# A change to a kernel

A Trainium2 kernel in raw Bass for eight cores. Each change is traced through the code before it is run; then its result is given, and at the end why.

## The inputs

From the reference program:

~~~python
D_MODEL = 1024
BATCH = 32
SEQ = 2048
DEPTH = 1
CHUNK = 64
RET_HEADS = 4
RET_HEAD_DIM = 128
RET_WIDTH = RET_HEADS * RET_HEAD_DIM
ROPE_BASE = 10000.0
SG_BLOCK = 128
SG_GROUPS = 4
SG_DIM = 128
SG_WIDTH = SG_GROUPS * SG_DIM
MIX_WIDTH = RET_WIDTH + SG_WIDTH
IN_SPLITS = (RET_WIDTH, RET_WIDTH, RET_WIDTH, RET_WIDTH, SG_WIDTH, SG_WIDTH)
IN_WIDTH = sum(IN_SPLITS)
D_FF = 4 * D_MODEL
PLE_DIM = 256
EPS = 1e-6
kernel_name = "hybrid_retention_gmlp_streaming_layer"
def setup_inputs(seed: int = 0) -> dict:
    key = jax.random.key(seed)
    ks = jax.random.split(key, 20)
    f32 = jnp.float32
    nrm = lambda k, shape, scale: jax.random.normal(k, shape, f32) * scale
    gain = lambda k, shape: 1.0 + 0.01 * jax.random.normal(k, shape, f32)
    return {
        "x": jax.random.normal(ks[0], (BATCH, SEQ, D_MODEL), f32),
        "p": jax.random.normal(ks[1], (DEPTH, BATCH, SEQ, PLE_DIM), f32),
        "g_mix": gain(ks[2], (DEPTH, D_MODEL)),
        "w_in": nrm(ks[3], (DEPTH, D_MODEL, IN_WIDTH), D_MODEL ** -0.5),
        "ret_norm_g": gain(ks[4], (DEPTH, RET_WIDTH)),
        "sg_norm_g": gain(ks[5], (DEPTH, SG_WIDTH)),
        "w_s": nrm(ks[6], (DEPTH, SG_GROUPS, SG_BLOCK, SG_BLOCK), SG_BLOCK ** -0.5),
        "b_s": gain(ks[7], (DEPTH, SG_GROUPS, SG_BLOCK)),
        "w_out": nrm(ks[8], (DEPTH, MIX_WIDTH, D_MODEL), MIX_WIDTH ** -0.5),
        "g_ffn": gain(ks[9], (DEPTH, D_MODEL)),
        "w_ff1": nrm(ks[10], (DEPTH, D_MODEL, D_FF), D_MODEL ** -0.5),
        "w_ff2": nrm(ks[11], (DEPTH, D_FF, D_MODEL), D_FF ** -0.5),
        "g_ple": gain(ks[12], (DEPTH, D_MODEL)),
        "w_ple_gate": nrm(ks[13], (DEPTH, D_MODEL, D_MODEL), D_MODEL ** -0.5),
        "w_ple": nrm(ks[14], (DEPTH, PLE_DIM, D_MODEL), PLE_DIM ** -0.5),
        "g_final": gain(ks[15], (D_MODEL,)),
    }
~~~

## The kernel

This version passes the check below. Parts that the changes do not touch are left out, as marked.

~~~python
import contextlib
import heapq
import numpy as np
import concourse.bass as bass
import concourse.mybir as mybir
from concourse.bass_utils import run_bass_kernel_spmd
F32 = mybir.dt.float32
BF16 = mybir.dt.bfloat16
AF = mybir.ActivationFunctionType
ALU = mybir.AluOpType
D = 1024
SEQ = 2048
TT = 512
NB = 4
EPS = 1e-6
N_CORES = 8
SEQ_PER_CORE = 4
TPS = SEQ // TT
# ... lines 19 to 26 left out
for _i in range(2):
    GAIN["wg%d" % _i] = 16
class Buf:
    __slots__ = ("pool", "seq", "slot", "left", "end", "writers", "readers", "ops")
    def __init__(self, pool):
        self.pool = pool
        self.slot = None
        self.left = 0
        self.end = 0.0
        self.writers = {}
        self.readers = {}
class Pool:
    def __init__(self, name, n, ordered=True):
        self.name, self.n, self.ordered = name, n, ordered
        self.next = 0
        self.free = [(0.0, i) for i in range(n)]
        self.bufs = []
        self.window = None
        self.lowest = 0
        self.taken = set()
class Op:
# ... lines 48 to 54 stand in the diff
        self.pools = {}
    def pool(self, name, n, ordered=True):
        self.pools[name] = Pool(name, n, ordered)
    def buf(self, pool):
        b = Buf(pool)
        b.seq = None
        return b
    def add(self, alts, reads=(), writes=(), vt=0.0, dma=None, nbytes=0, lock=(), margin=0.0):
        op = Op()
        op.alts = {e: d for e, (d, f) in alts.items()}
        op.fns = {e: f for e, (d, f) in alts.items()}
        op.eng = op.fn = None
        op.reads, op.writes, op.vt = list(reads), list(writes), vt
        op.dma, op.nbytes, op.lock, op.margin = dma, nbytes, lock, margin
        op.idx = len(self.ops)
        op.users, op.done = [], False
        deps = {}
        bufs = {}
        for b, s in op.reads:
            w = b.writers.get(s)
            if w is not None:
                deps[w.idx] = w
            bufs[id(b)] = b
        for b, s in op.writes:
            w = b.writers.get(s)
            if w is not None:
                deps[w.idx] = w
            for r in b.readers.get(s, ()):
                deps[r.idx] = r
            bufs[id(b)] = b
        for b, s in op.reads:
            b.readers.setdefault(s, []).append(op)
        for b, s in op.writes:
            b.writers[s] = op
            b.readers[s] = []
        deps.pop(op.idx, None)
        op.deps = list(deps.values())
        op.nwait = len(op.deps)
        for d in op.deps:
            d.users.append(op)
        op.bufs = [b for b in bufs.values() if b.pool is not None]
        for b in op.bufs:
            if b.seq is None:
                b.seq = (op.vt, op.idx)
                self.pools[b.pool].bufs.append(b)
            b.left += 1
        self.ops.append(op)
        return op
# ... lines 103 to 216 left out
class Tracker:
# ... lines 218 to 226 left out
        st = self.phys.get(k)
# ... lines 228 to 240 left out
    def add(self, op):
        eng, dma = op.eng, op.dma
# ... lines 243 to 355 left out
MM = 0.2160
MS = 0.056
def t_dve(n, mode=1):
    return (n / mode + 150) / 960.0
def t_act(n):
    return 0.19 + n / 1200.0
T512 = 0.62
A512P = 0.69
P512 = 1.29
TINY = 0.17
TILE = 190.0
KN_NSLOT = dict(ring=5, TG=4, x=15, hT=16, qk=8, v=6, ktok=2, PT=2, y=2, sq=2, pT=1,
                rot=1, rel=3, rsB=4, scr=7, st=14, hl=2, rT=2, psum=8, Sbf=2)
C_GAIN, C_RET, C_SG, C_FIN, C_KD, C_EPSQ, C_DEC, C_W = 0, 24, 28, 32, 40, 44, 48, 52
def build(nseq):
    NT = nseq * TPS
    nc = bass.Bass("TRN2", target_bir_lowering=False, dynamic_dma_scratch_size=64)
    def din(name, shape, dt=F32):
        return nc.dram_tensor(name, list(shape), dt, kind="ExternalInput").ap()
    xT_d = din("xT", [NT, 128, 8, TT])
    pT_d = din("pT", [NT, 128, 2, TT])
# ... lines 377 to 385 left out
    out_d = nc.dram_tensor("out", [NT, 128, 8, TT], F32, kind="ExternalOutput").ap()
# ... lines 387 to 393 left out
    def sb(name, shape, dt):
        return es.enter_context(nc.sbuf_tensor(name, list(shape), dt))
    with es:
        T = {}
# ... lines 398 to 407 left out
        T["pT"] = sb("pTs", [128, N["pT"], 2, TT], BF16)
# ... lines 409 to 411 left out
        T["scr"] = sb("scr", [128, N["scr"], 512], F32)
        T["st"] = sb("st", [128, N["st"], 40], F32)
        T["hl"] = sb("hl", [128, N["hl"], 12], BF16)
        T["rT"] = sb("rT", [12, N["rT"], 128], BF16)
        T["Sbf"] = sb("Sbf", [128, N["Sbf"], 512], BF16)
        wple = sb("wple_s", [128, 2, D], BF16)
        Sst = sb("Sst", [128, 512], F32)
        ident = sb("ident", [128, 128], BF16)
        sel = sb("sel", [12, 512], BF16)
        ones = sb("ones", [128, 1], BF16)
        cs = sb("cs_s", [128, C_W], F32)
# ... lines 423 to 425 left out
        NEGH = sb("NEGH", [128, 4], F32)
        psum = es.enter_context(nc.psum_tensor("ps", [128, 8, 512], F32))
        def ap(b):
            return T[b.pool][:, b.slot]
        def ps(b):
            return psum[:, b.slot, :]
        def psb(b):
            return psum[:, b.slot, :].bitcast(BF16)
        def stc(b, i, n=1):
            return T["st"][:, b.slot, i:i + n]
        C = {}
        def const(name):
            C[name] = g.buf(None)
            return (C[name], 0)
        def c(name):
            return (C[name], 0)
        def csc(i, n=1):
            return cs[:, i:i + n]
        def dma(out, in_, reads, writes, vt, key, nbytes, q="sp", margin=0.0):
            g.add({q: (0.1, lambda e: e.dma_start(out=out(), in_=in_()))}, reads, writes, vt, dma=key, nbytes=nbytes,
# ... lines 446 to 455 stand in the diff
        sI = g.buf("x")
        dma(lambda: ap(sI)[:, 0, 0:128], lambda: ident_d[:, :], [], [(sI, 0)], -98.91, lambda: ("x2", sI.slot), 65536)
        dma(lambda: ap(sI)[0:12, 1, :], lambda: sel_d[:, :], [], [(sI, 1)], -98.91, lambda: ("x3", sI.slot), 16384)
        g.add({"dve": (0.2, lambda e: e.tensor_copy(out=ident[:, :], in_=ap(sI)[:, 0, 0:128]))},
              [(sI, 0)], [const("ident")], V0)
        g.add({"dve": (0.3, lambda e: e.tensor_copy(out=sel[:, :], in_=ap(sI)[0:12, 1, :]))},
              [(sI, 1)], [const("sel")], V0)
        g.add({"pool": (0.3, lambda e: e.memset(NEGH[:, :], -0.5))}, [], [const("NEGH")], V0)
        g.add({"pool": (0.3, lambda e: e.memset(ones[:, :], 1.0))}, [], [const("ones")], V0)
        g.add({"dve": (TINY, lambda e: e.tensor_scalar(out=csc(C_RET, 4), in0=csc(C_RET, 4), scalar1=0.5 * 128.0 ** 0.5, scalar2=None,
                                                      op0=ALU.mult))}, [c("cs")], [const("reth")], V0 + 1)
# ... lines 467 to 469 left out
        dma(lambda: ap(sW).rearrange("p a b -> p (a b)")[:, 0:640], lambda: wm_d[:, :], [], [(sW, 0), (sW, 1)], 14.0,
            lambda: ("x2", sW.slot), 327680)
        g.add({"dve": (0.7, lambda e: e.tensor_tensor(
            out=wsTb[:, :].rearrange("p (g i) -> p g i", g=4),
            in0=ap(sW)[:, 0, :].rearrange("p (g i) -> p g i", g=4),
            in1=ap(sW)[:, 1:2, 0:128].to_broadcast([128, 4, 128]), op=ALU.mult))},
            [(sW, 0), (sW, 1)], [const("wsTb")], 20.0)
        wb_buf = {}
        def UB(b):
            return [(b, k) for k in range(8)]
# ... lines 480 to 485 left out
        def load_unit(name, vt, wbvt=30.0, late=0.0):
# ... lines 487 to 489 left out
            if name not in wb_buf:
                wb_buf[name] = g.buf(None)
                for i in range(4):
# ... lines 493 to 495 left out
                    if name == "v":
                        mu = g.buf("st")
                        v8 = lambda s=s: ap(s).rearrange("p a (h d) -> p (a h) d", h=4)
                        g.add({"dve": (1.25, lambda e, v8=v8, mu=mu: e.reduce_sum(out=stc(mu, 0, 8), in_=v8(),
                                                                                axis=mybir.AxisListType.X))},
                              [(s, 0), (s, 1)], [(mu, 0)], vt + 1)
                        g.add({"dve": (TINY, lambda e, mu=mu: e.tensor_scalar(
                            out=stc(mu, 8, 8), in0=stc(mu, 0, 8), scalar1=1.0 / 128.0, scalar2=None, op0=ALU.mult))},
                            [(mu, 0)], [(mu, 1)], vt + 1)
                        g.add({"pool": (2.45, lambda e, v8=v8, mu=mu: e.tensor_tensor(
                            out=v8(), in0=v8(), in1=stc(mu, 8, 8)[:, :, None].to_broadcast([128, 8, 128]),
                            op=ALU.subtract))},
                            [(mu, 1), (s, 0), (s, 1)], [(s, 0), (s, 1)], vt + 1, lock=("pool",))
                    sc = unit_scale(name, 2 * i)
                    if sc is not None:
                        for j in range(2):
                            kc = 2 * i + j
                            col, cn = unit_scale(name, kc)
                            def o_(kc=kc):
                                return ap(b)[:, kc, :]
                            def i_(s=s, j=j):
                                return ap(s)[:, j, :]
                            g.add(both(512,
# ... lines 519 to 533 stand in the diff
                dma(lambda: ap(b).rearrange("p k n -> p (k n)"), lambda: wb_d[u], [(wb_buf[name], 0)], UB(b),
                    vt, lambda: (ring, b.slot), 1048576)
            return b
        for kc in range(2):
            s = g.buf("x")
            dma(lambda s=s: ap(s).rearrange("p a b -> p (a b)"), lambda kc=kc: wple_d[:, kc, :], [], [(s, 0), (s, 1)],
                TILE * 1.6, lambda s=s: ("xl", s.slot), 524288)
            g.add(both(1024, lambda e, s=s, kc=kc: e.tensor_scalar(
                out=wple[:, kc, :], in0=ap(s).rearrange("p a b -> p (a b)"), scalar1=0.5, scalar2=None, op0=ALU.mult),
                lambda e, s=s, kc=kc: e.activation(out=wple[:, kc, :], in_=ap(s).rearrange("p a b -> p (a b)"),
                                                   func=AF.Copy, scale=0.5)),
                  [(s, 0), (s, 1)], [const("wple%d" % kc)], TILE * 1.6 + 1, lock=("dve",))
        Sst_b = g.buf(None)
        prev = {"Sbf": None}
        def mmgroup(out, lhs, rhs, n, start=0, total=None):
            total = n if total is None else total
# ... lines 550 to 554 left out
            return {"pe": (n * MM, fn)}
        def transposes(outb, srcf, n):
            def fn(e):
                r = None
                for k in range(n):
                    r = e.transpose(out=psb(outb)[:, k * 128:(k + 1) * 128], in_=srcf(k), identity=ident[:, :])
                return r
            return {"pe": (n * MS, fn)}
        X = {}
        def xk(t, k):
            return ap(X[t][k // 2])[:, k % 2, :]
        def xr(t, k):
            return (X[t][k // 2], k % 2)
        def load_x(t, vt):
            X[t] = [g.buf("x") for _ in range(4)]
            for j in range(4):
# ... lines 571 to 612 stand in the diff
                                                              op=ALU.mult))}, [(st, "rs")], [(st, "d")], vt)
                g.add({"dve": (TINY + .02, lambda e: e.tensor_tensor(
                    out=stc(st, 16, 16).rearrange("p (b h) -> p b h", b=4),
                    in0=stc(st, 8, 4)[:, :, None].to_broadcast([128, 4, 4]),
                    in1=csc(C_KD, 4)[:, None, :].to_broadcast([128, 4, 4]), op=ALU.mult))},
                    [(st, "d"), c("cs")], [(st, "r2")], vt)
# ... lines 619 to 655 stand in the diff
        class Cell:
            def __init__(self, v, sc):
                self.v, self.sc = v, sc
            def adv(self, us):
                self.v += us * self.sc
        class Mixer:
            pass
        def m_prep(t, vx, vn):
            m = Mixer()
            m.t, m.tp = t, t % TPS
            load_x(t, vx)
            m.n1 = cast(t, vn)
            m.st, m.rb = norm(t, 0, vn)
            m.A1 = [(m.n1, j) for j in range(4)]
            m.qp = "hT" if t == 1 else "qk"
            m.vp = "hT" if t == 1 else "v"
            m.qk, m.V, m.KT, m.PT, m.GS, m.YR, m.SVN = {}, {}, {}, {}, {}, {}, {}
            return m
        def m_rot(m, vt):
            m.rot = g.buf("x" if m.t == 1 else "rot")
            dma(lambda: ap(m.rot).rearrange("p a b -> p (a b)"), lambda: ROT_d[m.tp].rearrange("p a b -> p (a b)"), [],
                [(m.rot, 0)], vt, lambda: ("xl" if m.t == 1 else "rl", m.rot.slot), 524288)
        def m_qk(m, u, base, vt):
# ... lines 679 to 687 left out
            for h in range(4):
# ... lines 689 to 694 left out
                m1, m2 = g.buf("scr"), g.buf("scr")
# ... lines 696 to 713 left out
                fad = lambda e, m1=m1, m2=m2, o=o: e.tensor_tensor(out=ap(o), in0=ap(m1), in1=ap(m2), op=ALU.add)
                g.add({"pool": (P512, fad), "dve": (0.78, fad)}, [(m1, 0), (m2, 0), (m2, 1)], [(o, 0)], vt.v,
                      lock=("pool", "dve"))
# ... lines 717 to 733 left out
        def m_X2(m, b, vt):
# ... lines 735 to 745 left out
            p2 = g.buf("psum")
# ... lines 747 to 753 left out
            o2 = m.PT[b] = g.buf("PT")
# ... lines 755 to 764 left out
        def m_Y(m, b, vt):
# ... lines 766 to 772 left out
            def pv(e):
                r = None
                for h in range(4):
                    hs = slice(h * 128, (h + 1) * 128)
# ... lines 777 to 781 left out
            if not last:
                bu = g.buf("psum")
                def upd(e):
                    r = None
                    for h in range(4):
                        hs = slice(h * 128, (h + 1) * 128)
# ... lines 788 to 793 left out
                else:
                    fd = lambda e: e.tensor_tensor(
                        out=Sst[:, :].rearrange("p (h d) -> p h d", h=4), in0=Sst[:, :].rearrange("p (h d) -> p h d", h=4),
                        in1=csc(C_DEC, 4)[:, :, None].to_broadcast([128, 4, 128]), op=ALU.mult)
                    g.add({"pool": (P512, fd), "dve": (T512 + .1, fd)}, [(Sst_b, 0), c("cs")], [(Sst_b, 0)], vt.v,
                          lock=("pool", "dve"))
                    g.add({"dve": (T512, lambda e: e.tensor_tensor(out=Sst[:, :], in0=Sst[:, :], in1=ps(bu), op=ALU.add))},
                          [(bu, 0), (Sst_b, 0)], [(Sst_b, 0)], vt.v)
                nb = prev["Sbf"] = g.buf("Sbf")
# ... lines 803 to 807 left out
            def ssq(e):
                r = None
                for h in range(4):
                    hs = slice(h * 128, (h + 1) * 128)
# ... lines 812 to 829 left out
        def m_yT(m, b, vt):
# ... lines 831 to 833 left out
            o_ = lambda: ap(ym)[:, 0:4, b * 128:(b + 1) * 128]
            i_ = lambda: psb(p)[:, 0:512].rearrange("p (k n) -> p k n", k=4)
# ... lines 836 to 838 left out
        def m_ret(m, u, vt):
# ... lines 840 to 842 left out
            for b in range(NB):
# ... lines 844 to 846 left out
                if b + 2 < NB:
# ... lines 848 to 850 left out
                vt.adv(8 * MM)
            m_yT(m, NB - 1, vt)
        def m_sv(m, u, vt):
            for b in range(NB):
                p = tok_mm(m, u, b, vt)
                svg, s3 = g.buf("scr"), g.buf("st")
                g.add({"act": (A512P, lambda e, p=p, svg=svg, b=b: e.activation(
                    out=ap(svg), in_=ps(p), func=AF.Gelu_apprx_tanh, scale=stc(m.st, 4 + b)))},
                      [(p, 0), (m.st, "rs")], [(svg, 0)], vt.v)
                g.add({"dve": (T512, lambda e, s3=s3, svg=svg: e.bn_stats(out=stc(s3, 0, 6), in_=ap(svg)))},
                      [(svg, 0)], [(s3, "s6")], vt.v)
                g.add({"dve": (0.18, lambda e, s3=s3: e.bn_aggr(out=stc(s3, 6, 2), in_=stc(s3, 0, 6)))},
                      [(s3, "s6")], [(s3, "mv")], vt.v)
                g.add({"dve": (TINY, lambda e, s3=s3: e.tensor_scalar(out=stc(s3, 8), in0=stc(s3, 7), scalar1=EPS,
                                                                    scalar2=None, op0=ALU.add))},
                      [(s3, "mv")], [(s3, "a")], vt.v)
# ... lines 867 to 876 stand in the diff
            for k in range(4):
                ks = slice(k * 128, (k + 1) * 128)
                p = g.buf("psum")
                g.add(mmgroup(lambda p=p: ps(p), lambda kc, ks=ks: ap(u)[:, kc, ks],
                              lambda kc: ap(n1)[:, kc, :], 8), UB(u) + m.A1, [(p, 0)], vt.v)
                ug = g.buf("scr")
                g.add({"dve": (T512, lambda e, p=p, ug=ug: e.tensor_tensor(out=ap(ug), in0=ps(p), in1=ap(m.rb), op=ALU.mult))},
                      [(p, 0), (m.rb, 0)], [(ug, 0)], vt.v)
                g.add({"act": (t_act(512), lambda e, ug=ug: e.activation(out=ap(ug), in_=ap(ug), func=AF.Gelu_apprx_tanh))},
                      [(ug, 0)], [(ug, 0)], vt.v)
                vt.adv(8 * MM)
                p2 = g.buf("psum")
                def sg(e, p2=p2, ks=ks):
                    r = None
                    for b in range(NB):
                        r = e.matmul(ps(p2)[:, b * 128:(b + 1) * 128], ap(m.SVN[b])[:, ks], wsTb[:, ks],
                                     start=True, stop=True)
                    return r
                g.add({"pe": (4 * MS, sg)}, [(m.SVN[b], 0) for b in range(NB)] + [c("wsTb")], [(p2, 0)], vt.v)
                s = g.buf("scr")
                g.add({"dve": (T512 + .04, lambda e, k=k, ks=ks, s=s, p2=p2: e.scalar_tensor_tensor(
                    out=ap(s).rearrange("p (b i) -> p b i", b=NB), in0=ps(p2).rearrange("p (b i) -> p b i", b=NB),
# ... lines 899 to 901 left out
                g.add({"pool": (P512, fm), "dve": (T512, fm)}, [(s, 0), (ug, 0)], [(ym, 4 + k)], vt.v,
                      lock=("pool", "dve"))
                vt.adv(4 * MS)
        def m_out(m, us, vt):
            t, ym = m.t, m.ym
            YA = [(ym, i) for i in range(8)]
            for d in range(8):
                u = us[d // 4]
                js = slice((d % 4) * 128, (d % 4 + 1) * 128)
# ... lines 911 to 927 left out
        def f_up(t, u, n, h, vt):
            n2, rb = N2[t]
# ... lines 930 to 939 left out
        def f_down(t, us, dh, h, vt):
            n = len(us)
            fb = [g.buf("psum") for _ in range(4)]
            for fg in range(n):
                u = us[fg]()
                for j in range(4):
                    js = slice(j * 128, (j + 1) * 128)
# ... lines 947 to 962 left out
        def gate(t, v0, span):
            vt = Cell(v0, span / 20.0)
            s = g.buf("x")
            dma(lambda: ap(s).rearrange("p a b -> p (a b)"), lambda: pT_d[t].rearrange("p k n -> p (k n)"), [],
                [(s, 0), (s, 1)], v0 - 35, lambda: ("xl", s.slot), 524288)
            pt = g.buf("pT")
            g.add(both(1024, lambda e: e.tensor_copy(out=ap(pt), in_=ap(s)),
                       lambda e: e.activation(out=ap(pt), in_=ap(s), func=AF.Copy)), [(s, 0), (s, 1)], [(pt, 0)], v0 - 30,
                  lock=("dve",))
            n3 = cast(t, v0 - 10)
            rb = norm(t, 2, v0 - 10)[1]
            A3 = [(n3, j) for j in range(4)]
            us = None
            for d in range(8):
                if d % 4 == 0:
                    u = load_unit("wg%d" % (d // 4), vt.v - 25)
                js = slice((d % 4) * 128, (d % 4 + 1) * 128)
                ds = slice(d * 128, (d + 1) * 128)
                p, p2, gt = g.buf("psum"), g.buf("psum"), g.buf("scr")
                g.add(mmgroup(lambda p=p: ps(p), lambda k, u=u, js=js: ap(u)[:, k, js], lambda k: ap(n3)[:, k, :], 8),
                      UB(u) + A3, [(p, 0)], vt.v)
                g.add({"dve": (T512, lambda e, p=p, gt=gt: e.tensor_tensor(out=ap(gt), in0=ps(p), in1=ap(rb), op=ALU.mult))},
                      [(p, 0), (rb, 0)], [(gt, 0)], vt.v)
                g.add({"act": (t_act(512), lambda e, gt=gt: e.activation(out=ap(gt), in_=ap(gt), func=AF.Tanh, scale=0.5))},
                      [(gt, 0)], [(gt, 0)], vt.v)
                g.add(mmgroup(lambda p2=p2: ps(p2), lambda k, ds=ds: wple[:, k, ds], lambda k: ap(pt)[:, k, :], 2),
                      [(pt, 0), c("wple0"), c("wple1")], [(p2, 0)], vt.v)
                g.add({"dve": (T512, lambda e, p2=p2, gt=gt: e.scalar_tensor_tensor(
                    out=ap(gt), in0=ap(gt), scalar=1.0, in1=ps(p2), op0=ALU.add, op1=ALU.mult))},
                    [(gt, 0), (p2, 0)], [(gt, 0)], vt.v)
                fad = lambda e, gt=gt, d=d: e.tensor_tensor(out=xk(t, d), in0=xk(t, d), in1=ap(gt), op=ALU.add)
                g.add({"pool": (P512, fad), "dve": (0.78, fad)}, [(gt, 0), xr(t, d)], [xr(t, d)], vt.v,
                      lock=("pool", "dve"))
                vt.adv(10 * MM)
            fb = norm(t, 3, vt.v)[1]
            for k in range(8):
                g.add({"dve": (T512 + .04, lambda e, k=k: e.scalar_tensor_tensor(
                    out=xk(t, k), in0=xk(t, k), scalar=csc(C_FIN + k), in1=ap(fb), op0=ALU.mult, op1=ALU.mult))},
                    [xr(t, k), (fb, 0), c("cs")], [xr(t, k)], vt.v, lock=("dve",))
                if k % 2 == 1:
                    j = k // 2
# ... lines 1004 to 1009 stand in the diff
            if t == 3:
                v0 += 70.0
                vt = Cell(v0, 0.6 * TILE / 66.0)
            m = m_prep(t, v0 - 45, v0 - 25)
            m_rot(m, v0 - 20)
            for name, base in (("q", 0), ("k", 4)):
                m_qk(m, load_unit(name, vt.v - 25), base, vt)
            m_v(m, load_unit("v", vt.v - 25), vt)
            m_ret(m, load_unit("g", vt.v - 25), vt)
            m_sv(m, load_unit("sv", vt.v - 25), vt)
            m_u(m, load_unit("u", vt.v - 25), vt)
            m_out(m, [load_unit("o%d" % h, vt.v - 25 + h) for h in range(2)], vt)
        def pair_front():
            vt = Cell(0.0, 1.0)
            LD = 60.0
# ... lines 1025 to 1031 stand in the diff
            m_rot(m1, -69.0)
            m_qk(m1, uq, 0, vt)
            m_qk(m1, uk, 4, vt)
# ... lines 1035 to 1048 stand in the diff
            m_out(m1, uo, vt)
            vt.sc = (2 * TILE - vt.v) / 222.0
            for q in range(4):
                h = {0: {}, 1: {}}
                for n in range(2):
                    u = load_unit("w1_%d" % (2 * q + n), vt.v - LD)
                    for t in (0, 1):
                        f_up(t, u, n, h[t], vt)
                for dh in range(2):
                    u = load_unit("w2_%d_%d" % (dh, q), vt.v - LD)
                    for t in (0, 1):
                        f_down(t, [lambda: u], dh, h[t], vt)
        for t in range(NT):
            if t == 0:
                pair_front()
            elif t >= 2:
                mixer(t)
                ffn(t)
            if t >= 1:
                for s in ((0, 1) if t == 1 else (t,)):
                    v0 = (t + 1 + 0.08) * TILE
                    span = 0.3 * TILE
# ... lines 1071 to 1080 stand in the diff
        build.order = order
        tr = Tracker()
        for op in order:
            tr.add(op)
        tr.finalize()
        final_keys = list(tr.dma_cum)
        sems = {}
        for e in ("pe", "act", "dve", "pool"):
            sems[e] = es.enter_context(nc.semaphore("s_" + e))
        for i, k in enumerate(tr.dma_cum):
            sems[("dma", k)] = es.enter_context(nc.semaphore("d%d" % i))
        for k, v in tr.dma_cum.items():
            assert v < 60000, (k, v)
        with nc.Block() as block:
# ... lines 1095 to 1107 left out
            def _(eobj):
                _emit_engine("sp", eobj, tr, sems)
                for k in final_keys:
                    eobj.wait_ge(sems[("dma", k)], tr.dma_cum[k])
    return nc
def make_in_maps(inputs, n_cores, nseq):
    f32 = np.float32
    cst = _host_consts()
    NT = nseq * TPS
# ... lines 1117 to 1120 left out
    cs = np.concatenate(
# ... lines 1122 to 1130 left out
    wg = np.asarray(inputs["w_ple_gate"], f32)[0]
    col = {"q": 0, "k": 1, "v": 2, "g": 3, "u": 4, "sv": 5}
# ... lines 1133 to 1149 left out
    wple = np.asarray(inputs["w_ple"], f32)[0].reshape(2, 128, D).transpose(1, 0, 2)
# ... lines 1151 to 1162 left out
    for ci in range(n_cores):
        b0 = ci * nseq
        m = dict(shared)
        xs = x[b0:b0 + nseq].reshape(nseq * SEQ, D)
# ... lines 1167 to 1171 left out
def kernel(x, p, g_mix, w_in, ret_norm_g, sg_norm_g, w_s, b_s, w_out, g_ffn,
# ... lines 1173 to 1179 left out
    NT = SEQ_PER_CORE * TPS
# ... lines 1181 to 1183 left out
~~~

## The check

Each version is built for the chip and then run in the instruction-level simulator with its race detector on. The run must end, and the outputs must be finite and agree with the reference within bounds. A version can fail by a data race, a semaphore race, a deadlock, NaN or inf, wrong values, a read of memory that it has not written, or a refusal by the build. The simulator fills memory that was never written with NaN and refuses most reads of bytes that still belong to an earlier tile.

## Change 1, to the kernel above

~~~diff
--- before.py
+++ after.py
@@ -48,7 +48,7 @@
     __slots__ = ("eng", "alts", "fns", "fn", "reads", "writes", "vt", "deps", "users", "nwait", "ready",
                  "bufs", "idx", "dma", "nbytes", "start", "end", "lock", "marked", "key", "val", "waits",
                  "clock", "rank", "done", "margin")
-SEM_LAT = {"pe": 0.30, "act": 0.12, "dve": 0.19, "pool": 0.17, "sp": 0.05}
+SEM_LAT = {"pe": 0.30, "act": 0.12, "dve": 0.19, "pool": 0.17, "sp": 2.0}
 class Graph:
     def __init__(self):
         self.ops = []
@@ -446,10 +446,12 @@
                   margin=margin)
         def cload(name, dst, src, vt, nbytes=65536):
             dma(lambda: dst, lambda: src, [], [const(name)], vt, "c_" + name, nbytes)
-        def both(n, fd, fa=None, mode=2):
+        def both(n, fd, fa=None, mode=2, pool=False):
             a = {"dve": (t_dve(n, mode), fd)}
             if fa is not None:
                 a["act"] = (t_act(n), fa)
+            if pool:
+                a["pool"] = (0.15 + n * 0.0017, fd)
             return a
         V0 = -100.0
         cload("cs", cs[:, :], cs_d[:, :], V0, 24576)
@@ -519,15 +521,15 @@
                                        lambda e, o_=o_, i_=i_, col=col: e.tensor_scalar(
                                            out=o_(), in0=i_(), scalar1=csc(col), scalar2=None, op0=ALU.mult),
                                        lambda e, o_=o_, i_=i_, col=col: e.activation(
-                                           out=o_(), in_=i_(), func=AF.Copy, scale=csc(col))),
-                                  [(s, j), c(cn)], [(b, kc)], vt + 1, lock=("dve",))
+                                           out=o_(), in_=i_(), func=AF.Copy, scale=csc(col)), pool=True),
+                                  [(s, j), c(cn)], [(b, kc)], vt + 1, lock=("dve", "pool"))
                     else:
                         def o2(i=i):
                             return ap(b)[:, 2 * i:2 * i + 2, :]
                         g.add(both(1024,
                                    lambda e, o2=o2, s=s: e.tensor_copy(out=o2(), in_=ap(s)),
-                                   lambda e, o2=o2, s=s: e.activation(out=o2(), in_=ap(s), func=AF.Copy)),
-                              [(s, 0), (s, 1)], [(b, 2 * i), (b, 2 * i + 1)], vt + 1, lock=("dve",))
+                                   lambda e, o2=o2, s=s: e.activation(out=o2(), in_=ap(s), func=AF.Copy), pool=True),
+                              [(s, 0), (s, 1)], [(b, 2 * i), (b, 2 * i + 1)], vt + 1, lock=("dve", "pool"))
                 dma(lambda: wb_d[u], lambda: ap(b).rearrange("p k n -> p (k n)"), UB(b), [(wb_buf[name], 0)],
                     vt + wbvt, lambda: ("ws" + ring, b.slot), 1048576, margin=late)
             else:
@@ -571,42 +573,47 @@
                 dma(lambda b=X[t][j]: ap(b).rearrange("p a b -> p (a b)"),
                     lambda j=j: xT_d[t, :, 2 * j:2 * j + 2, :].rearrange("p a b -> p (a b)"), [],
                     [(X[t][j], 0), (X[t][j], 1)], vt + 0.01 * j, lambda b=X[t][j]: ("xl", b.slot), 524288)
-        def norm(t, which, vt):
+        def norm(t, which, vt, half=None):
+            c0, W = (0, TT) if half is None else (half * 256, 256)
+            nb = W // 128
+            xreg = (lambda j: [(X[t][j], 0), (X[t][j], 1)]) if half is None else (lambda j: [(X[t][j], "h%d" % half)])
             p, st = g.buf("psum"), g.buf("st")
             acc = None
             for j in range(4):
                 s = g.buf("sq")
-                g.add({"act": (t_act(1024), lambda e, s=s, j=j: e.activation(out=ap(s), in_=ap(X[t][j]), func=AF.Square))},
-                      [(X[t][j], 0), (X[t][j], 1)], [(s, 0)], vt)
-                if t < 2 and which < 2:
+                g.add({"act": (t_act(2 * W), lambda e, s=s, j=j: e.activation(
+                    out=ap(s)[:, :, 0:W], in_=ap(X[t][j])[:, :, c0:c0 + W], func=AF.Square))},
+                      xreg(j), [(s, 0)], vt)
+                if (t < 2 and which < 2) or (t == NT - 1 and which >= 2):
                     def psums(e, a=s, j=j):
                         r = None
                         for k in range(2):
-                            for b in range(NB):
+                            for b in range(nb):
                                 r = e.matmul(ps(p)[:, b:b + 1], ap(a)[:, k, b * 128:(b + 1) * 128], ones[:, :],
-                                             start=(j == 0 and k == 0 and b == 0), stop=(j == 3 and k == 1 and b == NB - 1))
+                                             start=(j == 0 and k == 0 and b == 0), stop=(j == 3 and k == 1 and b == nb - 1))
                         return r
-                    g.add({"pe": (0.45, psums)}, [(s, 0), c("ones")], [(p, 0)], vt)
+                    g.add({"pe": (0.055 * 2 * nb, psums)}, [(s, 0), c("ones")], [(p, 0)], vt)
                 elif acc is None:
                     acc = s
                 else:
-                    g.add({"dve": (0.70, lambda e, s=s, a=acc: e.tensor_tensor(out=ap(a), in0=ap(a), in1=ap(s), op=ALU.add))},
+                    g.add({"dve": (0.17 + W * 0.00105, lambda e, s=s, a=acc: e.tensor_tensor(
+                        out=ap(a)[:, :, 0:W], in0=ap(a)[:, :, 0:W], in1=ap(s)[:, :, 0:W], op=ALU.add))},
                           [(s, 0), (acc, 0)], [(acc, 0)], vt, lock=("dve",))
             if acc is not None:
-                g.add({"dve": (0.45, lambda e, a=acc: e.tensor_tensor(out=ap(a)[:, 0, :], in0=ap(a)[:, 0, :],
-                                                                     in1=ap(a)[:, 1, :], op=ALU.add))},
+                g.add({"dve": (0.17 + W * 0.00055, lambda e, a=acc: e.tensor_tensor(
+                    out=ap(a)[:, 0, 0:W], in0=ap(a)[:, 0, 0:W], in1=ap(a)[:, 1, 0:W], op=ALU.add))},
                       [(acc, 0)], [(acc, 0)], vt, lock=("dve",))
                 def sums(e, a=acc):
                     r = None
-                    for b in range(NB):
+                    for b in range(nb):
                         r = e.matmul(ps(p)[:, b:b + 1], ap(a)[:, 0, b * 128:(b + 1) * 128], ones[:, :], start=True, stop=True)
                     return r
-                g.add({"pe": (0.26, sums)}, [(acc, 0), c("ones")], [(p, 0)], vt)
-            g.add({"dve": (TINY, lambda e: e.tensor_scalar(out=stc(st, 0, 4), in0=ps(p)[:, 0:4], scalar1=1.0 / D,
+                g.add({"pe": (0.065 * nb, sums)}, [(acc, 0), c("ones")], [(p, 0)], vt)
+            g.add({"dve": (TINY, lambda e: e.tensor_scalar(out=stc(st, 0, nb), in0=ps(p)[:, 0:nb], scalar1=1.0 / D,
                                                           scalar2=EPS, op0=ALU.mult, op1=ALU.add))},
                   [(p, 0)], [(st, "ms")], vt)
-            g.add({"pool": (1.05, lambda e: e.tensor_tensor(out=stc(st, 4, 4), in0=stc(st, 0, 4), in1=NEGH[:, 0:4],
-                                                           op=ALU.pow))},
+            g.add({"pool": (1.05 if nb == 4 else 0.75, lambda e: e.tensor_tensor(
+                out=stc(st, 4, nb), in0=stc(st, 0, nb), in1=NEGH[:, 0:nb], op=ALU.pow))},
                   [(st, "ms"), c("NEGH")], [(st, "rs")], vt)
             if which == 0:
                 g.add({"dve": (TINY, lambda e: e.tensor_tensor(out=stc(st, 8, 4), in0=stc(st, 4, 4), in1=stc(st, 4, 4),
@@ -619,37 +626,41 @@
                 g.add({"dve": (TINY, lambda e: e.tensor_scalar(out=stc(st, 12, 4), in0=stc(st, 4, 4), scalar1=0.5,
                                                               scalar2=None, op0=ALU.mult))},
                       [(st, "rs")], [(st, "rh")], vt)
-            hl, rT, p1, p2 = g.buf("hl"), g.buf("rT"), g.buf("psum"), g.buf("psum")
-            g.add({"dve": (TINY, lambda e: e.tensor_copy(out=ap(hl)[:, 0:4], in_=stc(st, 4, 4)))},
+            hl, rT = g.buf("hl"), g.buf("rT")
+            g.add({"dve": (TINY, lambda e: e.tensor_copy(out=ap(hl)[:, 0:nb], in_=stc(st, 4, nb)))},
                   [(st, "rs")], [(hl, 0)], vt)
-            g.add({"dve": (TINY, lambda e: e.tensor_tensor(out=stc(st, 8, 4), in0=stc(st, 4, 4), in1=ap(hl)[:, 0:4],
+            g.add({"dve": (TINY, lambda e: e.tensor_tensor(out=stc(st, 8, nb), in0=stc(st, 4, nb), in1=ap(hl)[:, 0:nb],
                                                           op=ALU.subtract))},
                   [(st, "rs"), (hl, 0)], [(st, "d")], vt)
-            g.add({"dve": (TINY, lambda e: e.tensor_copy(out=ap(hl)[:, 4:8], in_=stc(st, 8, 4)))},
+            g.add({"dve": (TINY, lambda e: e.tensor_copy(out=ap(hl)[:, 4:4 + nb], in_=stc(st, 8, nb)))},
                   [(st, "d")], [(hl, 1)], vt)
-            g.add({"dve": (TINY, lambda e: e.tensor_tensor(out=ap(hl)[:, 8:12], in0=stc(st, 8, 4), in1=ap(hl)[:, 4:8],
+            g.add({"dve": (TINY, lambda e: e.tensor_tensor(out=ap(hl)[:, 8:8 + nb], in0=stc(st, 8, nb), in1=ap(hl)[:, 4:4 + nb],
                                                           op=ALU.subtract))},
                   [(st, "d"), (hl, 1)], [(hl, 2)], vt)
-            g.add({"pe": (0.1, lambda e: e.matmul(ps(p1)[0:12, 0:128], ap(hl), ident[:, :], start=True, stop=True))},
-                  [(hl, 0), (hl, 1), (hl, 2), c("ident")], [(p1, 0)], vt)
-            g.add({"dve": (0.3, lambda e: e.tensor_copy(out=T["rT"][:, rT.slot], in_=ps(p1)[0:12, 0:128]))},
-                  [(p1, 0)], [(rT, 0)], vt)
+            if nb < 4:
+                g.add({"pool": (0.2, lambda e: e.memset(ap(hl).rearrange("p (a b) -> p a b", a=3)[:, :, nb:4], 0.0))},
+                      [], [(hl, 3)], vt)
+            g.add({"pe": (0.1, lambda e: e.matmul(ps(p)[0:12, 128:256], ap(hl), ident[:, :], start=True, stop=True))},
+                  [(hl, 0), (hl, 1), (hl, 2), c("ident")] + ([(hl, 3)] if nb < 4 else []), [(p, 0), (p, 1)], vt)
+            g.add({"dve": (0.3, lambda e: e.tensor_copy(out=T["rT"][:, rT.slot], in_=ps(p)[0:12, 128:256]))},
+                  [(p, 1)], [(rT, 0)], vt)
             def bc(e):
                 r = None
-                for b in range(NB):
+                for b in range(nb):
                     bs = slice(b * 128, (b + 1) * 128)
-                    r = e.matmul(ps(p2)[:, bs], sel[:, bs], T["rT"][:, rT.slot], start=True, stop=True)
+                    r = e.matmul(ps(p)[:, bs], sel[:, bs], T["rT"][:, rT.slot], start=True, stop=True)
                 return r
-            g.add({"pe": (4 * MS, bc)}, [(rT, 0), c("sel")], [(p2, 0)], vt)
+            g.add({"pe": (nb * MS, bc)}, [(rT, 0), c("sel")], [(p, 0), (p, 1)], vt)
             rb = g.buf("rsB")
-            g.add({"act": (t_act(512), lambda e: e.activation(out=ap(rb), in_=ps(p2), func=AF.Copy))},
-                  [(p2, 0)], [(rb, 0)], vt)
+            g.add({"act": (t_act(W), lambda e: e.activation(out=ap(rb)[:, 0:W], in_=ps(p)[:, 0:W], func=AF.Copy))},
+                  [(p, 0), (p, 1)], [(rb, 0)], vt)
             return st, rb
-        def cast(t, vt):
+        def cast(t, vt, on_dve=False):
             dst = g.buf("TG")
             for j in range(4):
                 g.add(both(1024, lambda e, j=j: e.tensor_copy(out=ap(dst)[:, 2 * j:2 * j + 2, :], in_=ap(X[t][j])),
-                           lambda e, j=j: e.activation(out=ap(dst)[:, 2 * j:2 * j + 2, :], in_=ap(X[t][j]), func=AF.Copy)),
+                           None if on_dve else lambda e, j=j: e.activation(out=ap(dst)[:, 2 * j:2 * j + 2, :], in_=ap(X[t][j]),
+                                                                                 func=AF.Copy)),
                       [(X[t][j], 0), (X[t][j], 1)], [(dst, j)], vt, lock=("dve",))
             return dst
         N2 = {}
@@ -867,10 +878,11 @@
                 g.add({"pool": (0.6, lambda e, s3=s3: e.tensor_tensor(out=stc(s3, 9), in0=stc(s3, 8), in1=NEGH[:, 0:1],
                                                                     op=ALU.pow))},
                       [(s3, "a"), c("NEGH")], [(s3, "r")], vt.v)
-                o = m.SVN[b] = g.buf("v")
-                g.add({"dve": (0.58, lambda e, s3=s3, svg=svg, o=o: e.tensor_scalar(
-                    out=ap(o), in0=ap(svg), scalar1=stc(s3, 6), scalar2=stc(s3, 9), op0=ALU.subtract, op1=ALU.mult))},
-                    [(svg, 0), (s3, "mv"), (s3, "r")], [(o, 0)], vt.v, lock=("dve",))
+                o = m.SVN[b] = g.buf(m.vp)
+                fs = lambda e, s3=s3, svg=svg, o=o: e.tensor_scalar(
+                    out=ap(o), in0=ap(svg), scalar1=stc(s3, 6), scalar2=stc(s3, 9), op0=ALU.subtract, op1=ALU.mult)
+                g.add({"dve": (0.58, fs)} if m.t > 1 else {"dve": (0.58, fs), "pool": (1.1, fs)},
+                      [(svg, 0), (s3, "mv"), (s3, "r")], [(o, 0)], vt.v, lock=("dve", "pool"))
                 vt.adv(8 * MM)
         def m_u(m, u, vt):
             n1, ym = m.n1, m.ym
@@ -1004,6 +1016,77 @@
                     dma(lambda j=j: out_d[t, :, 2 * j:2 * j + 2, :].rearrange("p a b -> p (a b)"),
                         lambda j=j: ap(X[t][j]).rearrange("p a b -> p (a b)"), [(X[t][j], 0), (X[t][j], 1)], [],
                         vt.v - 20, lambda j=j: ("xs", X[t][j].slot), 524288)
+        def gate_halves(t, v0):
+            vt = Cell(v0, 1.0)
+            s = g.buf("x")
+            dma(lambda: ap(s).rearrange("p a b -> p (a b)"), lambda: pT_d[t].rearrange("p k n -> p (k n)"), [],
+                [(s, 0), (s, 1)], v0 - 35, lambda: ("xl", s.slot), 524288)
+            pt = g.buf("pT")
+            g.add(both(1024, lambda e: e.tensor_copy(out=ap(pt), in_=ap(s)),
+                       lambda e: e.activation(out=ap(pt), in_=ap(s), func=AF.Copy)), [(s, 0), (s, 1)], [(pt, 0)], v0 - 30,
+                  lock=("dve",))
+            n3 = cast(t, v0 - 10, True)
+            rb = norm(t, 2, v0 - 10)[1]
+            A3 = [(n3, j) for j in range(4)]
+            us = [load_unit("wg%d" % h, v0 - 25 + h) for h in range(2)]
+            for half in range(2):
+                hs = slice(half * 256, half * 256 + 256)
+                hk = "h%d" % half
+                for j in range(4):
+                    p, p2, gt = g.buf("psum"), g.buf("psum"), g.buf("scr")
+                    gv = lambda gt=gt: ap(gt).rearrange("p (d n) -> p d n", d=2)
+                    def zmm(e, p=p, j=j):
+                        r = None
+                        for dd in range(2):
+                            d = 2 * j + dd
+                            js = slice((d % 4) * 128, (d % 4 + 1) * 128)
+                            for k in range(8):
+                                r = e.matmul(ps(p)[:, dd * 256:(dd + 1) * 256], ap(us[d // 4])[:, k, js], ap(n3)[:, k, hs],
+                                             start=(k == 0), stop=(k == 7))
+                        return r
+                    def pmm(e, p2=p2, j=j):
+                        r = None
+                        for dd in range(2):
+                            d = 2 * j + dd
+                            for k in range(2):
+                                r = e.matmul(ps(p2)[:, dd * 256:(dd + 1) * 256], wple[:, k, d * 128:(d + 1) * 128],
+                                             ap(pt)[:, k, hs], start=(k == 0), stop=(k == 1))
+                        return r
+                    g.add({"pe": (8 * MM, zmm)}, UB(us[j // 2]) + A3, [(p, 0)], vt.v)
+                    g.add({"dve": (T512, lambda e, p=p, gv=gv: e.tensor_tensor(
+                        out=gv(), in0=ps(p).rearrange("p (d n) -> p d n", d=2),
+                        in1=ap(rb)[:, None, hs].to_broadcast([128, 2, 256]), op=ALU.mult))},
+                        [(p, 0), (rb, 0)], [(gt, 0)], vt.v)
+                    g.add({"act": (t_act(512), lambda e, gt=gt: e.activation(out=ap(gt), in_=ap(gt), func=AF.Tanh, scale=0.5))},
+                          [(gt, 0)], [(gt, 0)], vt.v)
+                    g.add({"pe": (2 * MM, pmm)}, [(pt, 0), c("wple0"), c("wple1")], [(p2, 0)], vt.v)
+                    g.add({"dve": (T512, lambda e, p2=p2, gt=gt: e.scalar_tensor_tensor(
+                        out=ap(gt), in0=ap(gt), scalar=1.0, in1=ps(p2), op0=ALU.add, op1=ALU.mult))},
+                        [(gt, 0), (p2, 0)], [(gt, 0)], vt.v)
+                    fad = lambda e, gv=gv, j=j: e.tensor_tensor(out=ap(X[t][j])[:, :, hs], in0=ap(X[t][j])[:, :, hs],
+                                                              in1=gv(), op=ALU.add)
+                    fa = {"dve": (0.78, fad)} if (half, j) == (1, 3) else {"pool": (P512, fad)}
+                    g.add(fa, [(gt, 0), (X[t][j], 0), (X[t][j], 1)], [(X[t][j], hk)], vt.v, lock=("pool", "dve"))
+                    vt.adv(10 * MM)
+                fb = norm(t, 3, vt.v + (0 if half else 6), half)[1]
+                vf = vt.v + (0 if half else 30)
+                for j in range(4):
+                    for dd in range(2):
+                        k = 2 * j + dd
+                        xh = lambda k=k: xk(t, k)[:, hs]
+                        if half == 0 and k % 4 == 3:
+                            g.add({"pool": (0.85, lambda e, xh=xh: e.tensor_tensor(out=xh(), in0=xh(), in1=ap(fb)[:, 0:256],
+                                                                                 op=ALU.mult))},
+                                  [(X[t][j], hk), (fb, 0)], [(X[t][j], hk + "d%d" % dd)], vf, lock=("pool",))
+                            g.add({"act": (t_act(256) + .1, lambda e, xh=xh, k=k: e.activation(
+                                out=xh(), in_=xh(), func=AF.Copy, scale=csc(C_FIN + k)))},
+                                [(X[t][j], hk + "d%d" % dd), c("cs")], [(X[t][j], hk + "d%d" % dd)], vf)
+                        else:
+                            g.add({"dve": (0.43, lambda e, k=k, xh=xh: e.scalar_tensor_tensor(
+                                out=xh(), in0=xh(), scalar=csc(C_FIN + k), in1=ap(fb)[:, 0:256], op0=ALU.mult, op1=ALU.mult))},
+                                [(X[t][j], hk), (fb, 0), c("cs")], [(X[t][j], hk + "d%d" % dd)], vf, lock=("dve",))
+                    dma(lambda j=j: out_d[t, :, 2 * j:2 * j + 2, hs], lambda j=j: ap(X[t][j])[:, :, hs],
+                        [(X[t][j], hk + "d0"), (X[t][j], hk + "d1")], [], vt.v - 20, lambda j=j: ("xs", X[t][j].slot), 262144)
         def mixer(t):
             v0 = (t - 1) * TILE
             vt = Cell(v0, 0.80 * TILE / 66.0)
@@ -1025,7 +1108,7 @@
             m0 = m_prep(0, -99.0, -50.0)
             uq = load_unit("q", -98.995, late=40.0)
             m_rot(m0, -98.9)
-            m1 = m_prep(1, -98.0, -45.0)
+            m1 = m_prep(1, -60.0, -45.0)
             uk = load_unit("k", -70.0, late=30.0)
             m_qk(m0, uq, 0, vt)
             m_qk(m0, uk, 4, vt)
@@ -1035,14 +1118,14 @@
             u = load_unit("v", -55.0, 80.0, 20.0)
             m_v(m0, u, vt)
             m_v(m1, u, vt)
-            u = load_unit("g", -45.0, 80.0, 20.0)
+            us = load_unit("sv", -45.0, 80.0, 20.0)
+            m_sv(m0, us, vt)
+            m_sv(m1, us, vt)
+            u = load_unit("g", -35.0, 80.0, 20.0)
             m_ret(m0, u, vt)
             m_ret(m1, u, vt)
-            us = load_unit("sv", -35.0, 80.0, 20.0)
             uu = load_unit("u", -25.0, 80.0, 20.0)
-            m_sv(m0, us, vt)
             m_u(m0, uu, vt)
-            m_sv(m1, us, vt)
             m_u(m1, uu, vt)
             uo = [load_unit("o%d" % h, vt.v - LD + 10 * h) for h in range(2)]
             m_out(m0, uo, vt)
@@ -1071,10 +1154,9 @@
                     if t == 1:
                         v0, span = 2 * TILE + 18.0 * s, 18.0
                     if t == NT - 1:
-                        v0 = NT * TILE + 40.0
-                    elif t == NT - 2:
-                        v0 = NT * TILE
-                    gate(s, v0, span)
+                        gate_halves(t, NT * TILE + 40.0)
+                    else:
+                        gate(s, v0, span)
         g.number()
         order = list_schedule(g)
         build.span = max(o.end for o in order)
~~~

### Trace

**Step 1. Hunks in order.**
- `SEM_LAT["sp"]` goes from 0.05 to 2.0.
- `both` gains `pool=`, which adds a Pool alternative.
- Weight casts gain that Pool alternative (SBUF `x` staging to ring slots).
- `norm` gains `half`, with `c0, W, nb, xreg`. Its `psums` path also serves `t == NT - 1, which >= 2`. One bank `p` replaces `p, p1, p2`, with regions 0 and 1. `hl` gains region 3.
- `cast` gains `on_dve`.
- `m_sv` takes SVN from `m.vp` and may run on Pool.
- `gate_halves` is new: `x`, `pT`, `TG`, ring, `psum`, `scr`, `rsB`, X regions `h0`, `h1`, `h0d0` and so on, and two output DMAs per X buffer on key `("xs", slot)`.
- `pair_front` loads tile 1 at -60 and places `sv` before `g`.
- The last tile calls `gate_halves`; tile NT-2 uses the ordinary `gate` time.

**Step 2. Latency and Pool alternatives.** `SEM_LAT` is named like a scheduling cost; its printed use is only the table. The Pool alternatives touch `ap(s)`, `ap(b)`, `csc(col)`, all SBUF, so the rule that GpSimd has no PSUM access is respected. `fs` reads `svg`, `stc(s3, 6)` and `stc(s3, 9)`, also SBUF, and binds `s3, svg, o` as defaults.

**Step 3. One bank in `norm`.** Does the transpose-like matmul overwrite sums not yet read? It writes `(p, 0), (p, 1)`, so it depends on the DVE reader of `(p, 0)`. `bc` writes both and depends on the DVE copy that read `(p, 1)`. ACT reads both. Each pair of engines on the bank is ordered. The `start` on columns 128:256 clears bits after the column sums are complete, and the PSUM page of the Trainium skill says that data survives such a clear. No accumulation is open.

**Step 4. `hl` with nb = 2.** The matmul reads 12 columns. The DVE instructions write 0:2, 4:6 and 8:10; the memset view `[:, :, 2:4]` writes 2:4, 6:8 and 10:12. All 12 are written, and `(hl, 3)` is among the reads. With nb = 2, `bc` uses `sel` blocks 0 and 1, and `rb` columns 0:256 are filled.

**Step 5. Slots in `pair_front`.** Tile 0 now holds 4 V buffers and wants 4 SVN from `v`, which has 6. Is that a cycle? SVN[2] and SVN[3] wait for V[0] and V[1], freed in `m_ret(m0)`. Meanwhile two `svg` of the 7 `scr` slots stay held, and the `sv` matmuls need no `v` slot. Five `scr` slots remain for others. Tile 1 wants 8 q/k, 4 V and 4 SVN in `hT`: 16 of 16. No cycle appears in the printed lines; the full body of `m_ret` is left out.

**Step 6. When do the stored functions run?** `g.add` stores `op.fns`. `ap(b)` indexes by `b.slot`, which is `None` in `Buf.__init__` and is not yet known at `add`. `order = list_schedule(g)` comes after the whole graph, and `_emit_engine` comes inside the block. Every stored lambda therefore runs after `gate_halves` has returned, and a name that is not a default argument has its last value.

**Step 7. Names in `gate_halves`.** The loop sets `hs = slice(half * 256, half * 256 + 256)`. Which functions bind it?
- `zmm(e, p=p, j=j)` uses `hs` free.
- `pmm(e, p2=p2, j=j)` uses `hs` free.
- the multiply by `ap(rb)[:, None, hs]` uses it free.
- `fad = lambda e, gv=gv, j=j` uses it free.
- `xh = lambda k=k: xk(t, k)[:, hs]` uses it free.
- the output `dma(lambda j=j: out_d[..., hs], lambda j=j: ap(X[t][j])[:, :, hs], ...)` uses it free.

After half 1, `hs` is 256:512. So all half 0 instructions are emitted on columns 256:512. `fb` is also reassigned per half and free in the final scalings, so half 0 scales with half 1's `fb`. By contrast `hk` is used in region keys evaluated at `add` time, so the dependencies still say `h0` and `h1`. Inside `norm`, `c0` and `W` belong to each call and are right.

**Step 8. Follow j = 0.** Bookkeeping for half 0: fad writes `(X0, "h0")`, the scalings write `h0d0`, `h0d1`, and the DMA reads those two. For half 1: fad writes `(X0, "h1")`, the scalings write `h1d0`, `h1d1`, and a second DMA follows. Nothing in half 1 lists an `h0` region. In bytes:
- DMA 0 reads X0 columns 256:512 and writes `out_d[t, :, 0:2, 256:512]`.
- DVE of half 1 writes X0 columns 256:512.
- DMA 1 reads the same X columns and writes the same DRAM bytes.

Does anything make half 1's scalings wait for DMA 0? A wait on `("xs", slot)` would come from a dependency on a reader of a shared region; `h0d0` and `h1d0` are distinct, as they must be if the halves are to overlap. The slot is not given to another buffer, so no reuse wait arises. The sp block waits for the total only at its end. Thus a DMA read and a later engine write of the same SBUF bytes are unordered. The two DMA writes to the same DRAM bytes are unordered too, and the DMA page says that sharing a queue gives no such order.

**Step 9. Other conflicts from the same cause.** Half 0's DVE scalings write X columns 256:512 while half 1's Pool fads read and write them; only `h0` against `h1` is recorded. Half 0's scalings also read half 1's `fb` while waiting only for half 0's, so its ACT write is not awaited. Output columns 0:256 of the last tile are never stored, which would show as NaN or wrong values if the run reached the comparison.

**Step 10. Could ordering arise by accident?** DVE scalings of half 0 may precede half 1's norm work on the DVE queue, so the `fb` conflict depends on the schedule. The DMA pair does not: no engine consumes DMA 0's completion before writing those bytes, or before DMA 1 is issued.

**Step 11. Remaining places.** Semaphore counts: two DMAs on one key add 32, and only the full total is awaited at the end. `zmm` finishes group dd = 0 before `start` of dd = 1. Shapes [128, 2, 256] agree.

**Step 12. Weighing.** The late-bound `hs` and `fb` make the region keys untrue. The race detector should meet unordered accesses to X columns 256:512, `fb` or the DRAM output before any comparison. Missing output columns rank second. The forecast is a data race.

Verdict before the run: it fails with a data race (chance of passing: 4 in 100).

### Result

The version failed with a data race.

~~~text
RaceCondition: Single-core race (core 0)
READ(xb) without proper synchronization with prior op WRITE(xb) which is Pool instruction #621, but this READ is only synchronized with Pool instructions through #620.
Prior Instruction I-29788 :  PL TensorTensor out=[dt.float32@xb_set+6400:[[15360, 128], [512, 2], [1, 256]]] in=[dt.float32@xb_set+6400:[[15360, 128], [512, 2], [1, 256]], dt.float32@scr_set+1536:[[3584, 128], [1, 512]]] op=AluOpType.add  update:S[s_pool]++1
Current Instruction I-29796 :  PL TensorTensor out=[dt.float32@xb_set+6400:[[15360, 128], [512, 2], [1, 256]]] in=[dt.float32@xb_set+6400:[[15360, 128], [512, 2], [1, 256]], dt.float32@scr_set+2048:[[3584, 128], [1, 512]]] op=AluOpType.add  update:S[s_pool]++1
~~~

## Trying a fix

Step 7 found it: `hs` and `fb` stay free. Both Pool adds name +6400 = 6*1024 + 256, columns 256:512 of one `x` slot, from `scr` slots 3 and 4. The second waits through #620, not #621, since `h0` and `h1` are separate regions. Each half needs its own bindings.

~~~diff
--- before.py
+++ after.py
@@ -1036,5 +1036,5 @@
                     p, p2, gt = g.buf("psum"), g.buf("psum"), g.buf("scr")
                     gv = lambda gt=gt: ap(gt).rearrange("p (d n) -> p d n", d=2)
-                    def zmm(e, p=p, j=j):
+                    def zmm(e, p=p, j=j, hs=hs):
                         r = None
                         for dd in range(2):
@@ -1045,5 +1045,5 @@
                                              start=(k == 0), stop=(k == 7))
                         return r
-                    def pmm(e, p2=p2, j=j):
+                    def pmm(e, p2=p2, j=j, hs=hs):
                         r = None
                         for dd in range(2):
@@ -1054,5 +1054,5 @@
                         return r
                     g.add({"pe": (8 * MM, zmm)}, UB(us[j // 2]) + A3, [(p, 0)], vt.v)
-                    g.add({"dve": (T512, lambda e, p=p, gv=gv: e.tensor_tensor(
+                    g.add({"dve": (T512, lambda e, p=p, gv=gv, hs=hs: e.tensor_tensor(
                         out=gv(), in0=ps(p).rearrange("p (d n) -> p d n", d=2),
                         in1=ap(rb)[:, None, hs].to_broadcast([128, 2, 256]), op=ALU.mult))},
@@ -1064,5 +1064,5 @@
                         out=ap(gt), in0=ap(gt), scalar=1.0, in1=ps(p2), op0=ALU.add, op1=ALU.mult))},
                         [(gt, 0), (p2, 0)], [(gt, 0)], vt.v)
-                    fad = lambda e, gv=gv, j=j: e.tensor_tensor(out=ap(X[t][j])[:, :, hs], in0=ap(X[t][j])[:, :, hs],
+                    fad = lambda e, gv=gv, j=j, hs=hs: e.tensor_tensor(out=ap(X[t][j])[:, :, hs], in0=ap(X[t][j])[:, :, hs],
                                                               in1=gv(), op=ALU.add)
                     fa = {"dve": (0.78, fad)} if (half, j) == (1, 3) else {"pool": (P512, fad)}
@@ -1074,7 +1074,7 @@
                     for dd in range(2):
                         k = 2 * j + dd
-                        xh = lambda k=k: xk(t, k)[:, hs]
+                        xh = lambda k=k, hs=hs: xk(t, k)[:, hs]
                         if half == 0 and k % 4 == 3:
-                            g.add({"pool": (0.85, lambda e, xh=xh: e.tensor_tensor(out=xh(), in0=xh(), in1=ap(fb)[:, 0:256],
+                            g.add({"pool": (0.85, lambda e, xh=xh, fb=fb: e.tensor_tensor(out=xh(), in0=xh(), in1=ap(fb)[:, 0:256],
                                                                                  op=ALU.mult))},
                                   [(X[t][j], hk), (fb, 0)], [(X[t][j], hk + "d%d" % dd)], vf, lock=("pool",))
@@ -1083,8 +1083,8 @@
                                 [(X[t][j], hk + "d%d" % dd), c("cs")], [(X[t][j], hk + "d%d" % dd)], vf)
                         else:
-                            g.add({"dve": (0.43, lambda e, k=k, xh=xh: e.scalar_tensor_tensor(
+                            g.add({"dve": (0.43, lambda e, k=k, xh=xh, fb=fb: e.scalar_tensor_tensor(
                                 out=xh(), in0=xh(), scalar=csc(C_FIN + k), in1=ap(fb)[:, 0:256], op0=ALU.mult, op1=ALU.mult))},
                                 [(X[t][j], hk), (fb, 0), c("cs")], [(X[t][j], hk + "d%d" % dd)], vf, lock=("dve",))
-                    dma(lambda j=j: out_d[t, :, 2 * j:2 * j + 2, hs], lambda j=j: ap(X[t][j])[:, :, hs],
+                    dma(lambda j=j, hs=hs: out_d[t, :, 2 * j:2 * j + 2, hs], lambda j=j, hs=hs: ap(X[t][j])[:, :, hs],
                         [(X[t][j], hk + "d0"), (X[t][j], hk + "d1")], [], vt.v - 20, lambda j=j: ("xs", X[t][j].slot), 262144)
         def mixer(t):
~~~

Half 0 now names columns 0:256 and half 1 columns 256:512, so the separate regions match disjoint bytes, each scaling reads its own `fb`, and both output halves are stored. No instruction, buffer or semaphore is added. What remains is a fault hidden so far: the two output DMAs on one `("xs", slot)` key, or region 3 of `hl` when its slot is reused. Neither looks faulty in the printed lines, so a pass is likely. Chance of passing: 85 in 100.

The patched version passed the check.

The patched version passes, so the run confirms that per-half bindings of `hs` and `fb` leave no race that this check reports; it was not run on a chip. This is a cure: each half reaches its own columns. No wait was added, and the change's halves and Pool alternatives stay. No run tested one binding alone, so the binding of each lambda is not proven necessary by itself.

## Why change 1 failed

A region key protects bytes only while the stored function reaches the bytes that the key stood for when `g.add` was called. The rule that such accesses need proper synchronization comes from the message; the late binding comes from the code. Before the change, `gate` ran its lambdas with `d=d`, `gt=gt` and `k=k`, and set `rb` and `fb` once per call.

A chip would be harmed, whatever order the Pool pair takes: by the code, both output DMAs of each `j` store columns 256:512, so columns 0:256 of the last tile are never stored (not run).

The trace in hindsight. The forecast was right. Step 7, resting on step 6, decided it. Its words "all half 0 instructions" are too wide: half 0's squares in `norm` read columns 0:256, as that step's own last sentence allows. The pair in the message is the `fad` of each half on one X buffer: in the printed lines only `fad` of `gate_halves` is a Pool add of that shape into an `x` slot, and within one half each `j` has its own buffer. That pair is not listed as such: step 8 follows the DMAs, and step 9 sets half 0's scalings against half 1's fads. The cause is the same. Steps 5, 6, 8, 10 and 11 lean on left-out bodies: `m_ret`, `_emit_engine` and `Tracker`.

The failing run stopped before it reported the DMA or `fb` conflicts, and the patch removes both. The patched version's pass also settles, for the simulator, the doubts about slots, `hl`, the shared bank and the two output DMAs on one key.

To carry over. When instruction lambdas are deferred, check the value that each free name in them has when they run (in a loop, often that of the last trip), and compare it with the dependency keys, which were evaluated when `g.add` was called.
